# A change to a kernel

A Trainium2 kernel in raw Bass. Each change is traced through the code before it is run; then its result is given, and at the end why.

## The inputs

From the reference program:

~~~python
D_MODEL = 1024
BATCH = 1
SEQ = 256
DEPTH = 2
GRID_W = 64
CTX_LEN = 256
N_MIXERS = 2
N_MAMBA = (DEPTH + 1) // 2
N_HYENA = DEPTH // 2
DEEPNORM_ALPHA = (2 * DEPTH) ** 0.25
DEEPNORM_BETA = (8 * DEPTH) ** -0.25
LN_EPS = 1e-5
RMS_EPS = 1e-5
SSM_INNER = 2 * D_MODEL
SSM_HEAD_DIM = 64
SSM_HEADS = SSM_INNER // SSM_HEAD_DIM
SSM_GROUPS = 4
SSM_STATE = 128
SSM_CHUNK = 128
SSM_CONV = 3
SSM_CONV_DIM = SSM_INNER + 2 * SSM_GROUPS * SSM_STATE
SSM_IN_DIM = SSM_INNER + SSM_CONV_DIM + 2 * SSM_HEADS
HYENA_ORDER = 2
HYENA_SHORT = 3
HYENA_EMB = 33
HYENA_FF = 64
HYENA_INNER_MLPS = 2
HYENA_STEEP_DECAY = 0.3
HYENA_GENTLE_DECAY = 1.5
HYENA_TARGET = 1e-2
HYENA_NORM_EPS = 1e-6
PEER_HEADS = 8
PEER_NKEYS = 128
PEER_EXPERTS = PEER_NKEYS * PEER_NKEYS
PEER_DK = 256
PEER_TOPK = 16
PEER_BLOCK = 128
kernel_name = 'hybrid_ssd_hyena_peer_dit'
~~~

The reference program's inputs, by name, type and shape:

~~~text
x: float32 [1, 256, 1024]
c: float32 [1, 1024]
ctx: float32 [1, 256, 1024]
c_ctx: float32 [1024]
ada_w: float32 [2, 1024, 6144]
ada_b: float32 [2, 6144]
ln_g: float32 [2, 2, 1024]
ln_b: float32 [2, 2, 1024]
m_w_in: float32 [1, 1024, 5184]
m_conv_w: float32 [1, 3, 3, 3072]
m_conv_b: float32 [1, 3072]
m_a_log: float32 [1, 2, 32]
m_dt_bias: float32 [1, 2, 32]
m_d: float32 [1, 32]
m_norm_w: float32 [1, 2048]
m_w_out: float32 [1, 2048, 1024]
h_w_in: float32 [1, 1024, 3072]
h_conv_w: float32 [1, 3, 3072]
h_conv_b: float32 [1, 3072]
h_f_w1: float32 [1, 33, 64]
h_f_b1: float32 [1, 64]
h_f_w2: float32 [1, 2, 64, 64]
h_f_b2: float32 [1, 2, 64]
h_f_w3: float32 [1, 64, 4096]
h_freq: float32 [1, 64]
h_bias: float32 [1, 2, 1024]
h_w_out: float32 [1, 1024, 1024]
p_wq: float32 [2, 1024, 2048]
p_k1: float32 [2, 8, 128, 128]
p_k2: float32 [2, 8, 128, 128]
p_u: float32 [2, 16384, 1024]
p_v: float32 [2, 16384, 1024]
~~~

## The kernel

This version passes the check below. Parts that the changes do not touch are left out, as marked.

~~~python
import math
from contextlib import ExitStack
import concourse.bass as bass
from concourse import mybir
F32 = mybir.dt.float32
F32R = mybir.dt.float32r
U32 = mybir.dt.uint32
ACT = mybir.ActivationFunctionType
ALU = mybir.AluOpType
AX = mybir.AxisListType
P = 128
D = 1024
KD = D // P
T = 256
# ... lines 15 to 20 left out
INNER = 2 * D
HEADS = 32
HD = 64
GROUPS = 4
HPG = HEADS // GROUPS
GW = HPG * HD
XBC_CT = (INNER + 2 * GROUPS * P) // P
# ... lines 28 to 32 left out
ADA_TILES = PARTS * KD
FRONT_ROWS = 2
Z_DOTS = (2,) * 8
# ... lines 36 to 42 stand in the diff
HY_FF = 64
HY_EMB = 33
PH = 8
NK = 128
TOPK = 16
# ... lines 48 to 62 left out
V_CW, V_CB, V_NW = 0, 216, 240
V_HCW, V_HCB, V_HB, V_C, V_AB = 256, 328, 352, 368, 384
V_LAG = V_AB + DEPTH * ADA_TILES
V_LNG = V_LAG + TT
# ... lines 67 to 72 stand in the diff
SPECTRA = ((0, 256, 0), (P, 256, 0), (1024, P, 1), (512 + P, 256, 1), (1280, P, 0))
(DC_F0, DC_F1, DC_F2, DC_B1, DC_B0, DC_B3, DC_IF2, DC_IF3, DC_IB2, DC_IB3, DC_TF2, DC_TB3) = range(12)
class BankPlan:
# ... lines 76 to 78 left out
    def use(self, key, bank):
        assert key not in self.where, key
        self.where[key] = (bank, self.count[bank], 0)
        self.count[bank] += 1
# ... lines 83 to 106 left out
        self.sem, self.n = sem, 0
# ... lines 108 to 115 left out
def build_in(nc, A, out, ctx):
    sems = {}
    def sem(name):
        if name not in sems:
            sems[name] = ctx.enter_context(nc.semaphore(name))
        return sems[name]
    def sb(scope, name, shape, dt=F32):
        return scope.enter_context(nc.sbuf_tensor(name, shape, dt))
    cst = sb(ctx, "constants", [P, 7, P])
# ... lines 125 to 134 left out
    lnt = sb(ctx, "layer_norm_tmp", [P, 2, 512])
    small = sb(ctx, "layer_norm_small", [P, TT, 24])
    folded = sb(ctx, "folded_bias", [P, KD])
    banks = ctx.enter_context(nc.psum_tensor("bank", [P, 8, 512], F32))
# ... lines 139 to 144 stand in the diff
        btok = sb(s, "B_tokens", [P, 4, GROUPS * P])
        dtb = sb(s, "dt_bias", [2 * HEADS, 1])
        aneg = sb(s, "a_log_rows", [P, 2 * HEADS])
        dskip = sb(s, "d_skip_rows", [P, HEADS])
        dt_t = sb(s, "dt", [P, 4, 2 * HEADS])
        a_t = sb(s, "a", [P, 4, 2 * HEADS])
        dec = sb(s, "decays", [P, 12, HEADS])
# ... lines 152 to 154 left out
        with ExitStack() as x:
            xtok = sb(x, "x_tokens", [P, 4, INNER])
            with ExitStack() as q:
                hThi = sb(q, "mixer_input_T_hi", [P, KD, 2 * T], F32R)
                hTlo = sb(q, "mixer_input_T_lo", [P, KD, 2 * T], F32R)
# ... lines 160 to 166 stand in the diff
        with ExitStack() as x:
            sb(x, "first_x_tokens", [P, 2, INNER])
            dtw_split = sb(x, "dt_weights_split", [P, KD, P], F32R)
        with ExitStack() as x:
            sb(x, "first_x_tokens_", [P, 2, INNER])
            out_w = [sb(x, f"out_weights{j}", [P, 2, D]) for j in range(2)]
            uT = sb(x, "output_input_T", [P, TT, INNER // P, P])
            out_w += [sb(x, f"out_weights{j}", [P, 2, D]) for j in range(2, 6)]
    out_w = [bcT[:, :, :].rearrange("p a b -> p (a b)").rearrange("p (k c) -> p k c", k=2),
             btok[:, :, :].rearrange("p a b -> p (a b)").rearrange("p (k c) -> p k c", k=2)] + [w[:, :, :] for w in out_w]
    wdt = xtok[:, 1, 0:KD * 2 * HEADS].rearrange("p (k c) -> p k c", k=KD)
    dtrow = xtok[0:2 * HEADS, 1, KD * 2 * HEADS:KD * 2 * HEADS + 2 * T]
    dthi, dtlo = (dtw_split[:, :, c:c + 2 * HEADS] for c in (0, 2 * HEADS))
# ... lines 180 to 187 stand in the diff
    c_rows = [s_row[:, :], work[:, 3072:4096]]
    zs = [work[:, j * 512:(j + 1) * 512] for j in range(2)]
# ... lines 190 to 198 left out
    S2 = work[:, :].rearrange("p (a b) -> p a b", a=2)
    yv = xtok[:, 0:2, :]
    gate.append(sb(ctx, "gate2", [P, D]))
    with ExitStack() as s:
# ... lines 203 to 218 left out
        pair = sb(s, "selected_pair", [P, 2, TOPK])
# ... lines 220 to 269 left out
    plan = BankPlan()
    full = [sem(f"bank{b}_full") for b in range(8)]
    read = [sem(f"bank{b}_read") for b in range(8)]
    def plan_peer(l):
        work_, sums = (2, 0) if l else (0, 2)
# ... lines 275 to 316 left out
    for ct in range(XBC_CT):
        plan.use(("xbc", ct), ct % 4)
# ... lines 319 to 324 stand in the diff
        for g in range(GROUPS):
            plan.use(("S2", d, g), 4 + g)
    for c in range(2):
        for g in range(GROUPS):
# ... lines 329 to 384 left out
    def rows(name, b):
        return A[name][b].rearrange("p (k c) -> p k c", k=2)
# ... lines 387 to 401 left out
    def stage_ada(l, b0, b1, ring=weight_ring):
        for b in range(b0, b1):
            ada_dots[0] += 2
            place[f"ada{l}_rows", b] = ring.add(rows(f"ada_rows{l}", b), (sem("modulation_rows_used"), ada_dots[0]))
    stage("ada0", 0, [A["ada_front"][n].rearrange("p (k c) -> p k c", k=4) for n in range(2 * FRONT_PARTS)],
          lambda n: by_bank(("ada0", n // 2)) if n % 2 else by_count())
    for n in range(XBC_CT // 2):
# ... lines 409 to 415 stand in the diff
        upto = FRONT_ROWS + 4 + sum(Z_DOTS[:b + 1]) // 2
        stage_ada(0, staged, upto)
        staged = upto
    stage_ada(0, staged, staged + 4)
# ... lines 420 to 440 left out
    def wait_read(eng, key, i=0):
        b, n = plan(key, i)
        eng.wait_ge(read[b], n + 1)
    def wait_full(eng, key, i=0):
        b, n = plan(key, i)
        eng.wait_ge(full[b], n + 1)
        return b
# ... lines 448 to 465 left out
    def weights_lo(eng, tt, name, hi, lo, q):
        eng.wait_ge(sem("weights_hi"), SPLIT[name] + q + 1)
        j = q % len(hi)
        tt(lo[j][:, :, :], half_block(name, q), hi[j][:, :, :].bitcast(F32), ALU.subtract).then_inc(sem("weights_lo"), 1)
# ... lines 470 to 476 left out
    def _(sp):
        for row, name in enumerate(("c", "c_ctx")):
            src = A["c"] if row == 0 else A["c_ctx"].unsqueeze(0)
            sp.dma_start(lnb[0:1, row, :], src).then_inc(sem(f"c_row{row}_in"), 16)
            if row == 0:
                sp.dma_start(vec[:], A["channel_vectors"]).then_inc(sem("vectors_in"), 16)
        def weights(n0, n1, ring=weight_ring):
            for n in range(n0, n1):
                if n >= len(ring.buffers):
                    sp.wait_ge(*ring.done[n - len(ring.buffers)])
                slot = ring.slot(n)[0]
                k = ring.blocks[n].shape[1]
                dst = ring.buffers[slot][:, :].rearrange("p (k c) -> p k c", k=k)
                sp.dma_start(dst, ring.blocks[n]).then_inc(ring.loaded[slot], 16)
        def at(*key):
            return place[key][1]
        def ln_rows(l, j):
            sp.wait_ge(sem("norms_applied"), TT * (2 * l + j))
            sp.dma_start(lnb[:, 0, :], A["ln_g"][l, j].partition_broadcast(P)).then_inc(sem("ln_rows_in"), 16)
            sp.dma_start(lnb[:, 1, :], A["ln_b"][l, j].partition_broadcast(P)).then_inc(sem("ln_rows_in"), 16)
        def ln_row(l):
            sp.wait_ge(sem("norms_applied"), TT * (2 * l + 1))
            sp.dma_start(lnb[0:1, 0, :], A["ln_g"][l, 1:2, :]).then_inc(sem("ln_row_in"), 16)
            sp.dma_start(lnb[0:1, 1, :], A["ln_b"][l, 1:2, :]).then_inc(sem("ln_row_in"), 16)
        def front(b):
            sp.dma_start(front_rows[b], rows("ada_rows0", b)).then_inc(sem(f"front_rows{b}_in"), 16)
        def tokens(half):
            k = slice(4 * half, 4 * half + 4)
            sp.dma_start(hT[:, k, :], A["tokens_T"].rearrange("p (k t) -> p k t", k=KD)[:, k, :]).then_inc(sem(f"tokens{half}_in"), 16)
        weights(0, 1)
        sp.dma_start(cst[:, C_ID, :], A["constants"][:, 0:P]).then_inc(sem("identity_in"), 16)
# ... lines 508 to 514 left out
        sp.dma_start(wdt, A["dt_weights"].rearrange("p (k c) -> p k c", k=KD)).then_inc(sem("dt_weights_in"), 16)
        sp.dma_start(dtb[:], A["m_dt_bias"].rearrange("o a b -> (a b) o")).then_inc(sem("dt_in"), 16)
        weights(7, 8)
# ... lines 518 to 524 stand in the diff
            (fv[:, 2:3], A["h_f_b2"][0, 1:2, :].rearrange("o f -> f o")), (fv[:, 3:4], A["h_freq"].rearrange("o f -> f o")),
# ... lines 526 to 539 stand in the diff
        sp.dma_start(hdram, hid[:, 0, :]).then_inc(sem("hidden_stored"), 16)
        weights(at("z", 7) + 1, at("ada1_rows", 6))
        def keys(l):
            sp.dma_start(kT[:, :, :], A["p_keys_T"][l].rearrange("p (r k) -> p r k", r=NROW)).then_inc(sem("keys_in"), 16)
# ... lines 544 to 555 left out
        sp.dma_start(fc[:, 0:FC_COLS], A["filter_constants"]).then_inc(sem("filter_in"), 16)
# ... lines 557 to 561 left out
        def filter_piece(m):
# ... lines 563 to 569 left out
            sp.dma_start(w3, halves(A["filter_weights"][m])).then_inc(sem("filter_weights_in"), 16)
            if o == 0:
                sp.dma_start(delta, A["decay_rates"][h * 512:(h + 1) * 512].partition_broadcast(P).rearrange("p (r c) -> p r c", r=2)).then_inc(sem("decay_rates_in"), 16)
# ... lines 573 to 581 left out
        sp.dma_start(hc[:], A["hyena_constants"]).then_inc(sem("hyena_in"), 16)
# ... lines 583 to 599 left out
    def _(pe):
        mm = nc.tensor.matmul
        def begin(key, i=0):
            b, n = plan(key, i)
            pe.wait_ge(read[b], n)
            return b
# ... lines 606 to 614 left out
        def gate_rows(l, j):
            pe.wait_ge(sem("gate_diagonals"), 2 * l + j + 1)
            diagonals = gdiag[:, :] if l else diagonal0[j]
            for h in range(2):
                b = begin(("gate", l, j, h))
                mm(ps[b][:, :], cst[:, C_ONE, :], diagonals[:, h * 512:(h + 1) * 512], start=True, stop=True).then_inc(full[b], 1)
        pe.wait_ge(sem("ones_row_set"), 1)
        for row in range(2):
            pe.wait_ge(sem("silu_c_rows"), row + 1)
            for h in range(2):
                b = begin(("c_row", row, h))
                mm(ps[b][:, :], ones_row, lnb[0:1, row, h * 512:(h + 1) * 512], start=True, stop=True).then_inc(full[b], 1)
# ... lines 627 to 665 left out
        def decay_sums():
            pe.wait_ge(sem("a_ready"), 1)
            b = begin("decay")
            F, B = slice(0, HEADS), slice(HEADS, 2 * HEADS)
            for n, terms in enumerate([
                [(C_GT, 0, F), (C_ONE, 1, F)], [(C_GT, 1, F)], [(C_GT, 2, F)],
                [(C_LT, 1, B), (C_ONE, 0, B)], [(C_LT, 0, B)], [(C_LT, 3, B)],
                [(C_LE, 2, F)], [(C_LE, 3, F)], [(C_GE, 2, B)], [(C_GE, 3, B)], [(C_ONE, 2, F)], [(C_ONE, 3, B)],
            ]):
                for j, (m, c, h) in enumerate(terms):
# ... lines 676 to 681 stand in the diff
                pe.wait_ge(sem("conv_silu"), r + 1)
                b = begin(("xT", n))
# ... lines 684 to 686 left out
        for q in range(XBC_CT):
# ... lines 688 to 690 left out
            for k in range(KD):
                if q == 0:
                    pe.wait_ge(sem("mixer_input_lo"), k + 1)
# ... lines 694 to 697 left out
                step_rows()
            elif q == 3:
# ... lines 700 to 705 stand in the diff
            chunks = (0, 1, 2) if d == 0 else (1, 0, 3)
            for n, c in enumerate(chunks):
                j = 3 * d + n
                if j:
                    pe.wait_ge(sem("x_weighted"), GROUPS + j)
# ... lines 711 to 733 left out
        def mix(i):
            c, g = divmod(i, GROUPS)
            for h in range(HPG):
# ... lines 737 to 757 stand in the diff
            for d in range(2):
                b = begin(("yoff", c, g, d))
                which, states = ("S1", S1) if c == d else ("S2", S2)
                wait_read(pe, (which, d, g))
                st = states[:, d, g * GW:(g + 1) * GW]
                mm(ps[b][:, :], ct_, st, start=True, stop=True).then_inc(full[b], 1)
# ... lines 764 to 786 left out
        def mixer_out(t, k0, k1):
            for k in range(k0, k1):
                if t == 0:
                    wait_read(pe, ("uT", k // 2))
                    pe.wait_ge(sem(f"out_weights{k // 2}_in"), 16)
# ... lines 792 to 1087 left out
    def _(pool):
        def peer(l):
            for s_ in range(PSTEPS):
                for k in range(TOPK):
# ... lines 1092 to 1098 left out
                    elif n < UVR - 2:
                        pool.wait_ge(sem("out_weights_used"), n + 2)
                    else:
                        wait_full(pool, ("mout", 3))
                    pool.indirect_dma_start(uv[slot][:, :], None, A[f"p_uv{l}"],
                                            bass.IndirectOffsetOnAxis(ap=chosen[:, s_, k:k + 1], axis=0)).then_inc(uv_loaded[slot], 16)
        pool.memset(ones_row, 1.0).then_inc(sem("ones_row_set"), 1)
        peer(0)
        phase_end(pool, 1)
        wait_full(pool, ("hout", 3))
        peer(1)
    @block.scalar
    def _(act):
        f = nc.scalar.activation
        def copy_out(key, out_, in_=None, func=ACT.Copy, **kw):
            b = wait_full(act, key)
            f(out_, ps[b][:, :] if in_ is None else in_(ps[b]), func, **kw).then_inc(read[b], 1)
        def silu_row(row):
            act.wait_ge(sem(f"c_row{row}_in"), 16)
# ... lines 1118 to 1135 left out
        def weights_hi(name, hi, q, used):
# ... lines 1137 to 1140 left out
            f(hi[q % j][:, :, :], half_block(name, q), ACT.Copy).then_inc(sem("weights_hi"), 1)
# ... lines 1142 to 1146 left out
        for k in range(KD + 2):
            if k in (0, 4):
                act.wait_ge(sem(f"tokens{k // 4}_in"), 16)
            if k < KD:
                f(hT[:, k, 0:T], hT[:, k, 0:T], ACT.Identity, scale=ada_c[:, 1, k:k + 1], bias=ada_c[:, 0, k:k + 1]).then_inc(sem("context_modulated"), 1)
            if k >= 2:
                act.wait_ge(sem("context_modulated"), k - 1)
                act.wait_ge(sem("latent_modulated"), k - 1)
                f(hThi[:, k - 2, :], hT[:, k - 2, :], ACT.Copy).then_inc(sem("mixer_input_hi"), 1)
        weights_hi("xbc", whi, 1, xbc_used)
        act.wait_ge(sem("dt_weights_in"), 16)
        f(dthi, wdt, ACT.Copy).then_inc(sem("dt_weights_hi"), 1)
        def step_exponential():
# ... lines 1160 to 1164 left out
            f(dtw[:, 1, :], dtw[:, 1, :], ACT.Exp, scale=-1.0).then_inc(sem("dt_exp"), 1)
        for q in range(XBC_CT + 2):
            if q == 2:
                act.wait_ge(sem("dt_in"), 16)
                copy_out("dt_rows", dtrow, lambda b: b[0:2 * HEADS, :], ACT.Identity, bias=dtb[:, 0:1])
            elif q == 5:
                step_exponential()
            elif q == 8:
# ... lines 1173 to 1179 stand in the diff
                b = wait_full(act, ("xbc", q))
                if q >= 3:
# ... lines 1182 to 1184 left out
                f(cacc[q % 3][:, c0:2 * T], ps[b][:, c0:2 * T], ACT.Identity, scale=conv_tap(q, 1, 1),
                  bias=vec[:, V_CB + ct:V_CB + ct + 1]).then_inc(read[b], 1)
# ... lines 1187 to 1194 left out
            if r >= 0:
# ... lines 1196 to 1199 left out
                if r in CONV_WITH_CTX:
                    n = CONV_WITH_CTX.index(r)
                    if n >= 2:
# ... lines 1203 to 1221 stand in the diff
            for d in range(2):
                if i >= 2:
                    wait_full(act, ("ydiag", *divmod(i - 2, GROUPS)))
# ... lines 1225 to 1233 stand in the diff
        def normed(g):
            for j in (2 * g, 2 * g + 1):
                b = wait_full(act, ("uT", j))
                for c in range(2):
                    ct = 2 * j + c
                    last = f(uT[:, :, ct, :], ps[b][:, c * T:(c + 1) * T].rearrange("p (t n) -> p t n", t=TT), ACT.Identity,
                             scale=vec[:, V_NW + ct:V_NW + ct + 1])
                last.then_inc(read[b], 1)
# ... lines 1242 to 1389 left out
        def hyena_block(i):
            n = HYENA_BLOCKS[i]
            b = wait_full(act, ("hu", n))
            for c in range(2):
                ct = 2 * n + c
                f(hyena_u(ct), ps[b][:, c * T:(c + 1) * T], ACT.Identity, scale=vec[:, V_HCW + 24 + ct:V_HCW + 24 + ct + 1],
                  bias=vec[:, V_HCB + ct:V_HCB + ct + 1])
# ... lines 1397 to 1421 left out
    def _(dve):
        step = Chain(sem("vector_steps"))
        V = nc.vector
        tt, ts, stt = V.tensor_tensor, V.tensor_scalar, V.scalar_tensor_tensor
        def after(n):
            dve.wait_ge(step.sem, n)
        def bc(ap, n, width):
            return ap.unsqueeze(2).to_broadcast([P, n, width])
        ada_dots_done = [0]
        def modulation_dot(l, m, row=0):
            b, half_ = divmod(m - ADA_FIRST[l], 2)
            if l == 0 and b < FRONT_ROWS:
                dve.wait_ge(sem(f"front_rows{b}_in"), 16)
                weights_ = front_rows[b][:, half_, :]
            else:
                weights_ = block_in(dve, place[f"ada{l}_rows", b])[:, half_ * D:(half_ + 1) * D]
            if ada_dots_done[0] < 2:
                for h in range(2):
                    wait_read(dve, ("c_row", row, h))
            if ada_dots_done[0]:
                dve.wait_ge(sem("modulation_rows_used"), ada_dots_done[0])
            o = ada_c if row else ada[l]
            stt(dotj[:, :], weights_, 1.0, c_rows[row], ALU.mult, ALU.mult,
                accum_out=o[:, m // KD, m % KD:m % KD + 1]).then_inc(sem("modulation_rows_used"), 1)
            ada_dots_done[0] += 1
# ... lines 1447 to 1450 left out
        def fold_gain(l, pair):
            o = KD * (2 * l + pair - 1)
            shift, scale = ada[l][:, 3 * pair, :], ada[l][:, 3 * pair + 1, :]
# ... lines 1454 to 1475 left out
        def sine_argument(j):
            b = wait_full(dve, ("hid", j))
            ts(hid[:, 1, :], ps[b][0:HY_FF, 0:T], fv[:, j:j + 1], fv[:, 3:4], ALU.add, ALU.mult).then_inc(read[b], 1)
# ... lines 1479 to 1487 left out
            ts(hid[:, 3, :], hid[:, 1, :], 3.1415925, -3.1415925, ALU.min, ALU.max).then_inc(sem("sine_argument"), 1)
# ... lines 1489 to 1494 left out
        bias = vec[:, V_AB:V_AB + 2 * KD].rearrange("p (n k) -> p n k", n=2)
        b = wait_full(dve, ("ada0_columns", 0))
        both = ps[b][:, 0:2 * KD].rearrange("p (k j) -> p k j", j=2)
        tt(ada_c[:, 0, :], both[:, :, 1], bias[:, 0, :], ALU.add).then_inc(sem("context_columns"), 1)
        tt(ada[0][:, 0, :], both[:, :, 0], bias[:, 0, :], ALU.add).then_inc(read[b], 1)
        dve.wait_ge(sem("modulation_rows_used"), ada_dots_done[0])
        stt(ada_c[:, 1, e:KD], ada_c[:, 1, e:KD], 1.0, bias[:, 1, e:KD], ALU.add, ALU.add).then_inc(sem("context_columns"), 1)
# ... lines 1502 to 1504 left out
        stt(ada_c[:, 1, 0:e], both[:, :, 1], 1.0, bias[:, 1, 0:e], ALU.add, ALU.add).then_inc(sem("context_columns"), 1)
        stt(ada[0][:, 1, 0:e], both[:, :, 0], 1.0, bias[:, 1, 0:e], ALU.add, ALU.add).then_inc(read[b], 1)
# ... lines 1507 to 1509 left out
        for k in range(KD + 3):
            if k in (0, 4):
                dve.wait_ge(sem(f"tokens{k // 4}_in"), 16)
            if k < KD:
                ts(hT[:, k, T:2 * T], hT[:, k, T:2 * T], ada[0][:, 1, k:k + 1], ada[0][:, 0, k:k + 1], ALU.mult, ALU.add).then_inc(sem("latent_modulated"), 1)
            if k >= 3:
                dve.wait_ge(sem("mixer_input_hi"), k - 2)
                tt(hTlo[:, k - 3, :], hT[:, k - 3, :], hThi[:, k - 3, :].bitcast(F32), ALU.subtract).then_inc(sem("mixer_input_lo"), 1)
        weights_lo(dve, tt, "xbc", whi, wlo, 1)
        dve.wait_ge(sem("dt_weights_hi"), 1)
        tt(dtlo, wdt, dthi.bitcast(F32), ALU.subtract).then_inc(sem("dt_weights_lo"), 1)
        def step_copy():
            b = wait_full(dve, "dt")
            V.tensor_copy(dtw[:, 0, :], ps[b][:, 0:256]).then_inc(read[b], 1)
        def step_plus_one():
            dve.wait_ge(sem("dt_exp"), 1)
            ts(dtw[:, 2, :], dtw[:, 1, :], 1.0, None, ALU.add).then_inc(sem("dt_plus_one"), 1)
# ... lines 1527 to 1539 left out
        def step_weights():
            n = step(tt(dtw[:, 3, :], dtw[:, 3, :], dtw[:, 4, :], ALU.mult))
            after(n)
            dtf = dt_t[:, :, :].rearrange("p a b -> p (a b)")
# ... lines 1544 to 1549 stand in the diff
            for j, (dc, c, d) in enumerate(cols):
                n = step(tt(wst[:, j, :], dec[:, dc, :], dt_t[:, c, d * HEADS:(d + 1) * HEADS], ALU.mult))
            after(n)
        def weigh_first(g):
# ... lines 1554 to 1556 left out
            tt(weighed[0][:, x].rearrange("p (h d) -> p h d", h=HPG), xtok[:, cols[0][1], x].rearrange("p (h d) -> p h d", h=HPG),
               bc(wst[:, 0, g * HPG:(g + 1) * HPG], HPG, HD), ALU.mult).then_inc(sem("x_weighted"), 1)
        def weigh(j):
            c = cols[j][1]
            if j == 1:
                wait_full(dve, ("xbc", XBC_CT - 1))
            elif j == 3:
                dve.wait_ge(sem("x_weighted_first_used"), 1)
            elif j == 4:
                wait_full(dve, ("S1", 0, GROUPS - 1))
            elif j == 5:
                wait_full(dve, ("S2", 0, GROUPS - 1))
            tt(weighed[j % 3].rearrange("p (h d) -> p h d", h=HEADS), xtok[:, c, :].rearrange("p (h d) -> p h d", h=HEADS),
               bc(wst[:, j, :], HEADS, HD), ALU.mult).then_inc(sem("x_weighted"), 1)
# ... lines 1571 to 1589 left out
        for q in range(XBC_CT):
            if q == 4:
                step_copy()
            elif q == 6:
# ... lines 1594 to 1599 stand in the diff
            if q == 8:
                step_sizes()
            elif q == 9:
# ... lines 1603 to 1606 left out
            for n, (i, j) in enumerate([(1, 0), (1, 2), (0, 1), (2, 1)]):
# ... lines 1608 to 1610 left out
                        grid_tap(q - 1, *corners.pop(0))
                if n == 3 and q + 2 < XBC_CT:
                    weights_lo(dve, tt, "xbc", whi, wlo, q + 2)
# ... lines 1614 to 1622 stand in the diff
            grid_tap(XBC_CT - 1, i, j)
        def later_state(d, g0, g1):
            for g in range(g0, g1):
# ... lines 1626 to 1628 left out
                n = step(tt(s2.rearrange("p (h d) -> p h d", h=HPG), S1[:, d, g * GW:(g + 1) * GW].rearrange("p (h d) -> p h d", h=HPG),
                            bc(t_, HPG, HD), ALU.mult))
                b = wait_full(dve, ("S2", d, g))
# ... lines 1632 to 1637 stand in the diff
        weigh(5)
        later_state(0, 2, GROUPS)
        later_state(1, 0, GROUPS)
        wait_full(dve, ("S1", 1, GROUPS - 1))
        wait_full(dve, ("S2", 1, GROUPS - 1))
        def heads(ap, n=HPG):
            return ap.rearrange("p (h d) -> p h d", h=n)
        def mixed(i):
            c, g = divmod(i, GROUPS)
            y, x = yv[:, c, g * GW:(g + 1) * GW], xtok[:, 2 + c, g * GW:(g + 1) * GW]
            b = wait_full(dve, ("ydiag", c, g))
            n = step(tt(heads(x), heads(x), bc(dskip[:, g * HPG:(g + 1) * HPG], HPG, HD), ALU.mult))
            tt(y, y, ps[b][:, :], ALU.add).then_inc(read[b], 1)
            after(n)
            wait_read(dve, ("ydiag", c, g))
# ... lines 1653 to 1655 left out
                dve.wait_ge(sem("scan_mixed"), 1)
            else:
# ... lines 1658 to 1668 stand in the diff
            after(n)
            wait_read(dve, ("cb", c, g))
            for d in range(2):
# ... lines 1672 to 1678 stand in the diff
                e = dec[:, (DC_IF2, DC_IB2)[d] + c, g * HPG:(g + 1) * HPG]
                o = y if d == 0 else lnt[:, 0, :]
                tt(heads(o), heads(ps[b][:, :]), bc(e, HPG, HD), ALU.mult).then_inc(read[b], 1)
# ... lines 1682 to 1688 stand in the diff
        mixed(2 * GROUPS - 1)
        modulation_bias(0, 2)
        def rms_mean(g):
            dve.wait_ge(sem("squares_summed"), TT * (g + 1))
            ts(ss[:, 8 + 2 * g:10 + 2 * g], ss[:, 2 * g:2 * g + 2], 1.0 / GW, EPS, ALU.mult, ALU.add).then_inc(sem("rms_mean"), 1)
# ... lines 1694 to 1721 left out
        def ln_stats(l, j, t, keys):
# ... lines 1723 to 1728 left out
            for h in range(2):
                b = wait_full(dve, keys[2 * t + h])
                tt(lnt[:, h, :], ps[b][:, :], gates[:, h * 512:(h + 1) * 512], ALU.mult).then_inc(read[b], 1)
# ... lines 1732 to 1740 left out
            ts(small[:, t, 14:15], small[:, t, 13:14], EPS, None, ALU.add).then_inc(sem("ln_variance"), 1)
        def ln_part(l, h):
            b = wait_full(dve, ("peer_out", l, h))
            c = slice(h * 512, (h + 1) * 512)
            tt(lnt[:, h, :], ps[b][:, :], gate[1 + l][:, c], ALU.mult).then_inc(read[b], 1)
# ... lines 1746 to 1748 left out
        def ln_variance(l):
            after(step(V.bn_aggr(small[:, 0, 12:14], small[:, 0, 0:12])))
            ts(small[:, 0, 14:15], small[:, 0, 13:14], EPS, None, ALU.add).then_inc(sem("ln_variance"), 1)
# ... lines 1752 to 2026 left out
        def order_gate(o, h):
            for c2 in (2 * h, 2 * h + 1):
# ... lines 2029 to 2043 left out
                stt(hv[:, 2 * c2:2 * c2 + 2, :], hyt, 0.5, hx[:, 8 * o + 2 * c2:8 * o + 2 * c2 + 2, :], ALU.mult, ALU.mult).then_inc(sem("order_done"), 2)
# ... lines 2045 to 2091 left out
def dft_tables(np):
# ... lines 2093 to 2100 left out
        m[0] *= 0.5
    return np.ascontiguousarray(np.concatenate(forward + twice_inverse, axis=1).astype(np.float32))
def shape_constants(np):
# ... lines 2104 to 2110 stand in the diff
    fb = np.linspace(1e-4, bands - 1, bands, dtype=f32)
    arg = (fb[:, None] * ang[None, :]).astype(f32).astype(np.float64)
    feats = np.concatenate([tl[None, :], np.cos(arg), -np.sin(arg)], axis=0).astype(f32)
# ... lines 2114 to 2119 stand in the diff
        "lag_times": np.ascontiguousarray(-tl.reshape(TT, P)),
        "decay_rates": rates.astype(f32),
# ... lines 2122 to 2125 left out
    return np.ascontiguousarray(np.concatenate([columns(given[n]) for n in (
        "m_conv_w", "m_conv_b", "m_norm_w", "h_conv_w", "h_conv_b", "h_bias", "c", "c_ctx", "ada_b", "lag_times", "ln_g", "ln_b")]).T)
# ... lines 2128 to 2172 left out
~~~

## The check

Each version is built for the chip and then run in the instruction-level simulator with its race detector on. The run must end, and the outputs must be finite and agree with the reference within bounds. A version can fail by a data race, a semaphore race, a deadlock, NaN or inf, wrong values, a read of memory that it has not written, or a refusal by the build. The simulator fills memory that was never written with NaN and refuses most reads of bytes that still belong to an earlier tile.

## Change 1, to the kernel above

~~~diff
--- before.py
+++ after.py
@@ -36,7 +36,11 @@
 CONV_TILES = (16, 17, 18, 19, 0, 1, 2, 3, 4, 5, 6, 7, 20, 21, 8, 9, 10, 11, 12, 13, 14, 15, 22, 23)
 CONV_WITH_CTX = tuple(q for q, ct in enumerate(CONV_TILES) if ct < CTX_CT)
 OUT_BLOCKS = INNER // P // 2
-CONV_DOTS = (1, 1, 2, 3, 4, 5, 6, 7)
+CONV_DOTS = tuple((1, m, q) for m, q in enumerate((1, 1, 2, 3, 4, 5, 6, 7))) + tuple((0, 2 * KD + m, q) for m, q in enumerate((11, 12, 13, 15)))
+SCAN_DOTS = KD - 4
+BIG = 1.0e30
+MASKED = 2.0 ** 100
+TINY = 2.0 ** -120
 WEIGH_FIRST = (16, 18, 20, 23)
 ORDER = 2
 HY_EPS = 1e-6
@@ -67,6 +71,7 @@
 V_LNB = V_LNG + 2 * DEPTH * KD
 V_COLS = V_LNB + 2 * DEPTH * KD
 C_ID, C_LE, C_GE, C_LT, C_GT, C_ONE, C_IOTA = range(7)
+I_QUAD, I_HEAD, I_LOW = 16, 24, 28
 H_FWD, H_INV, H_COLS = 0, 4 * P, 8 * P
 FC_WS, FC_WD, FC_W1, FC_COLS = 1536, 1664, 1792, 1920
 PIECES = 2 * ORDER
@@ -139,6 +144,8 @@
     ps = [banks[:, b, :] for b in range(8)]
     ident = cst[:, C_ID, :]
     with ExitStack() as s:
+        sums_later = sb(s, "sum_rows_later", [P, 4, 2 * T], F32R)
+    with ExitStack() as s:
         hT = sb(s, "mixer_input_T", [P, KD, 2 * T])
         bcT = sb(s, "BC_T", [P, 8, T])
         work = sb(s, "conv_work_or_state2", [P, 4096])
@@ -160,7 +167,8 @@
                 whi = [sb(q, f"weights_hi{j}", [P, KD, P], F32R) for j in range(2)]
                 wlo = [sb(q, f"weights_lo{j}", [P, KD, P], F32R) for j in range(2)]
             with ExitStack() as q:
-                aM = [sb(q, f"a_masked{j}", [P, HPG, P]) for j in range(2)]
+                quad = sb(q, "quad_rows", [P, 2 * GROUPS, P], F32R)
+                sums_first = sb(q, "sum_rows", [P, 2, 4, P], F32R)
                 EM0 = [sb(q, f"decay_times_cb{j}", [P, HPG, P]) for j in range(2)]
                 xw = [sb(q, f"x_weighted{j}", [P, INNER]) for j in range(2)]
                 S1 = sb(q, "state_ctx", [P, 2, INNER])
@@ -180,8 +188,15 @@
     dtw = lnb[:, :, :].rearrange("p a b -> p (a b)")[:, 0:1536].rearrange("p (n c) -> p n c", n=6)
     weighed = [lnb[:, :, :].rearrange("p a b -> p (a b)"), xw[0][:, :], xw[1][:, :]]
     EM = [EM0, [btok[:, 2 * d:2 * d + 2, :].rearrange("p a b -> p (a b)").rearrange("p (h b) -> p h b", h=HPG) for d in range(2)]]
-    xdt = [[xw[j][:, d * GW:(d + 1) * GW] for d in range(2)] for j in range(2)]
     cbm = hT[:, 6:8, 0:P]
+    minus_sums = hT[:, 6, P:2 * P].rearrange("p (a h) -> p a h", a=4)
+    sums_second = sums_later[:, :, 0:2 * P].rearrange("p (d a) (b t) -> p d a b t", d=2, b=2)
+    sum_rows = (sums_first[:, :, :, :].rearrange("p d (a b) t -> p d a b t", a=2), sums_second)
+    step_floor, log_steps = (hT[:, 6 + j, 0:P] for j in range(2))
+    one_or_pair = hT[:, 7, P:2 * P]
+    a_twice = lnt[:, 0, 0:2 * P].rearrange("p (n s h) -> p n s h", n=4, s=2)
+    sums, sums_rest = lnt[0:2 * HEADS, 0, :], lnt[:, 1, :]
+    sums_hi = EM0[0][0:2 * HEADS, 0:4, :].rearrange("p a b -> p (a b)").bitcast(F32R)
     front_rows = [w[:, :].rearrange("p (m c) -> p m c", m=2) for w in xw]
     ones_row = lnt[0:1, 0, 0:P]
     front_parts = [gate[p // 2][0:2, (p % 2) * 512:(p % 2 + 1) * 512] for p in range(FRONT_PARTS)]
@@ -319,6 +334,7 @@
     for n in range(CTX_CT):
         plan.use(("xT", n), 6 + n % 2)
     plan.use("decay", 4)
+    plan.use("sums", 5)
     for d in range(2):
         for g in range(GROUPS):
             plan.use(("S1", d, g), g)
@@ -409,7 +425,9 @@
         stage("xbc", n, [columns("m_in_blocks", INNER // BLK + CONV_TILES[2 * n] // 2)], lambda n: split_done("xbc", n))
         if 1 <= n < 5:
             stage_ada(1, n - 1, n)
-    stage_ada(0, FRONT_ROWS, FRONT_ROWS + 4)
+        elif 6 <= n < 8:
+            stage_ada(0, FRONT_ROWS + n - 6, FRONT_ROWS + n - 5)
+    stage_ada(0, FRONT_ROWS + 2, FRONT_ROWS + 4)
     staged = FRONT_ROWS + 4
     for b in range(8):
         stage("z", b, [columns("m_in_blocks", b)], lambda n: by_bank(("z", n)))
@@ -518,7 +536,7 @@
         sp.dma_start(cst[:, 1:7, :], A["constants"][:, P:7 * P].rearrange("p (a b) -> p a b", a=6)).then_inc(sem("constants_in"), 16)
         sp.dma_start(aneg[:], A["m_a_log"].rearrange("o a b -> (o a b)").partition_broadcast(P)).then_inc(sem("scan_rows_in"), 16)
         sp.dma_start(dskip[:], A["m_d"].rearrange("o b -> (o b)").partition_broadcast(P)).then_inc(sem("scan_rows_in"), 16)
-        weights(8, at("ada0_rows", FRONT_ROWS))
+        weights(8, at("ada0_rows", FRONT_ROWS + 2))
         sp.wait_ge(sem("mixer_input_lo"), KD)
         for dst, src in [
             (fv[:, 0:1], A["h_f_b1"].rearrange("o f -> f o")), (fv[:, 1:2], A["h_f_b2"][0, 0:1, :].rearrange("o f -> f o")),
@@ -526,14 +544,20 @@
             (fw1, A["h_f_w1"][0]), (fw2, A["h_f_w2"][0].rearrange("j a b -> a j b")), (feat, A["filter_features"]),
         ]:
             sp.dma_start(dst, src).then_inc(sem("filter_network_in"), 16)
+        sp.dma_start(one_or_pair, A["scan_constants"][:, 0:P]).then_inc(sem("scan_constants_in"), 16)
+        sp.dma_start(sums_rest[2 * HEADS:P, :], A["scan_constants"][2 * HEADS:P, P:]).then_inc(sem("scan_constants_in"), 16)
         sp.dma_start(xres[:], A["x"].rearrange("o (t p) d -> p (o t) d", p=P)).then_inc(sem("x_in"), 16)
-        weights(at("ada0_rows", FRONT_ROWS), at("z", 0))
+        weights(at("ada0_rows", FRONT_ROWS + 2), at("z", 0))
         sp.wait_ge(sem("x_weighted_first_used"), 2)
         ln_rows(0, 0)
         weights(at("z", 0), at("z", 2) + 1)
+        wait_full(sp, ("S2", 1, GROUPS - 1))
+        for b in (4, 5):
+            sp.dma_start(out_w[b], rows("m_out_blocks", b)).then_inc(sem(f"out_weights{b}_in"), 16)
         sp.wait_ge(sem("scan_mixed"), 1)
         for b in range(OUT_BLOCKS):
-            sp.dma_start(out_w[b], rows("m_out_blocks", b)).then_inc(sem(f"out_weights{b}_in"), 16)
+            if b not in (4, 5):
+                sp.dma_start(out_w[b], rows("m_out_blocks", b)).then_inc(sem(f"out_weights{b}_in"), 16)
             if b + 3 < 8:
                 weights(at("z", b + 2) + 1, at("z", b + 3) + 1)
         sp.wait_ge(sem("sine"), 3)
@@ -676,6 +700,12 @@
                     last = mm(ps[b][:, n * HEADS:(n + 1) * HEADS], cst[:, m, :], a_t[:, c, h],
                               start=(j == 0), stop=(j == len(terms) - 1))
             last.then_inc(full[b], 1)
+        def running_sums():
+            pe.wait_ge(sem("a_twice"), 1)
+            b = begin("sums")
+            for n in range(4):
+                last = mm(ps[b][0:2 * HEADS, n * P:(n + 1) * P], a_twice[:, n, :, :].rearrange("p s h -> p (s h)"), cst[:, (C_LE, C_GE)[n % 2], :], start=True, stop=True)
+            last.then_inc(full[b], 1)
         def conv_transposes(r):
             if r in CONV_WITH_CTX:
                 n = CONV_WITH_CTX.index(r)
@@ -700,6 +730,8 @@
                 step_columns()
             elif q == 12:
                 decay_sums()
+            elif q == 14:
+                running_sums()
             conv_transposes(q - 3)
         conv_transposes(XBC_CT - 3)
         for d in range(2):
@@ -737,21 +769,21 @@
                 if i == 2 * GROUPS - 1:
                     z_products(0, h // 4, 2 * (h % 4), 2 * (h % 4) + 2)
                 if h == 0:
-                    pe.wait_ge(sem("x_dt"), 2 * i + 2)
                     pe.wait_ge(sem("mixing_ready"), 2 * i + 2)
                     b = begin(("ydiag", c, g))
                 for d in range(2):
-                    last = mm(ps[b][:, h * HD:(h + 1) * HD], EM[i % 2][d][:, h, :], xdt[i % 2][d][:, h * HD:(h + 1) * HD],
+                    last = mm(ps[b][:, h * HD:(h + 1) * HD], EM[i % 2][d][:, h, :], xtok[:, 2 + c, g * GW + h * HD:g * GW + (h + 1) * HD],
                               start=(d == 0), stop=(d == 1))
             last.then_inc(full[b], 1)
         for i in range(2 * GROUPS):
             c, g = divmod(i, GROUPS)
             ct_ = bcT[:, 4 + g, c * P:(c + 1) * P]
+            if i == 0:
+                pe.wait_ge(sem("sums_split"), 1)
             for d in range(2):
-                pe.wait_ge(sem("a_masked"), 2 * i + d + 1)
                 for h in range(2):
                     b = begin(("seg", c, g, d, h))
-                    mm(ps[b][:, :], cst[:, (C_GT, C_LT)[d], :], aM[d][:, 4 * h:4 * h + 4, :].rearrange("p a b -> p (a b)"),
+                    mm(ps[b][:, :], quad[:, 2 * g + h, :], sum_rows[c][:, d, :, :, :].rearrange("p a b t -> p a (b t)"),
                        start=True, stop=True).then_inc(full[b], 1)
             b = begin(("cb", c, g))
             mm(ps[b][:, 0:P], bcT[:, g, c * P:(c + 1) * P], ct_, start=True, stop=True).then_inc(full[b], 1)
@@ -1173,7 +1205,18 @@
                 act.wait_ge(sem("dt_plus_one"), 1)
                 f(dtw[:, 3, :], dtw[:, 2, :], ACT.Ln).then_inc(sem("dt_log"), 1)
             elif q == 13:
-                copy_out("decay", dec[:, :, :].rearrange("p a b -> p (a b)"), lambda b: b[:, 0:12 * HEADS], ACT.Exp)
+                b = wait_full(act, "decay")
+                f(minus_sums.rearrange("p a h -> p (a h)"), ps[b][:, DC_IF2 * HEADS:(DC_IB3 + 1) * HEADS], ACT.Copy, scale=-1.0)
+                f(dec[:, :, :].rearrange("p a b -> p (a b)"), ps[b][:, 0:12 * HEADS], ACT.Exp).then_inc(read[b], 1)
+            elif q == 12:
+                act.wait_ge(sem("step_floor"), 1)
+                f(log_steps, step_floor, ACT.Ln).then_inc(sem("log_steps"), 1)
+                act.wait_ge(sem("a_ready"), 1)
+                f(a_twice, a_t[:, 2:4, :].rearrange("p c (d h) -> p (c d) h", d=2).unsqueeze(2).to_broadcast([P, 4, 2, HEADS]), ACT.Copy).then_inc(sem("a_twice"), 1)
+            elif q == 16:
+                copy_out("sums", sums, lambda b: b[0:2 * HEADS, :])
+            elif q == XBC_CT:
+                f(sums_hi, sums, ACT.Copy).then_inc(sem("sums_hi"), 1)
             if q < XBC_CT:
                 ct = conv_tile(q)
                 c0 = 0 if q in CONV_WITH_CTX else T
@@ -1203,19 +1246,24 @@
                         wait_full(act, ("xT", n - 2))
                     last = f(xc[n % 2], cacc[r % 3], ACT.Silu)
                 last.then_inc(sem("conv_silu"), 1)
-        def mask_a(i, d):
-            c, g = divmod(i, GROUPS)
-            for h in range(HPG):
-                hh = d * HEADS + g * HPG + h
-                last = f(aM[d][:, h, :], cst[:, (C_LE, C_GE)[d], :], ACT.Copy, scale=a_t[:, 2 + c, hh:hh + 1])
-            last.then_inc(sem("a_masked"), 1)
+        def quad_rows():
+            act.wait_ge(sem("scan_constants_in"), 32)
+            for n in range(2 * GROUPS):
+                f(quad[:, n, :], one_or_pair, ACT.Copy, scale=cst[:, C_IOTA, I_QUAD + n:I_QUAD + n + 1])
+        def sum_rows_split():
+            act.wait_ge(sem("sums_rest"), 1)
+            for c in range(2):
+                for j in range(4):
+                    last = f(sum_rows[c][:, :, j // 2, j % 2, :], sums_rest[:, c * 2 * P:(c + 1) * 2 * P].rearrange("p (d t) -> p d t", d=2),
+                             ACT.Copy, scale=cst[:, C_IOTA, I_HEAD + j:I_HEAD + j + 1])
+            last.then_inc(sem("sums_split"), 1)
         def context_states(d):
             for g in range(GROUPS):
                 copy_out(("S1", d, g), S1[:, d, g * GW:(g + 1) * GW])
-        act.wait_ge(sem("a_ready"), 1)
+        act.wait_ge(sem("scan_bias"), 1)
+        quad_rows()
         context_states(0)
-        for d in range(2):
-            mask_a(0, d)
+        sum_rows_split()
         context_states(1)
         for i in range(2 * GROUPS):
             c, g = divmod(i, GROUPS)
@@ -1225,9 +1273,11 @@
                 elif i == 1:
                     wait_full(act, ("S2", 1, GROUPS - 1))
                 for h in range(2):
-                    copy_out(("seg", c, g, d, h), EM[i % 2][d][:, 4 * h:4 * h + 4, :].rearrange("p a b -> p (a b)"), None, ACT.Exp)
-                if i + 1 < 2 * GROUPS:
-                    mask_a(i + 1, d)
+                    b = wait_full(act, ("seg", c, g, d, h))
+                    for j in range(4):
+                        hh = g * HPG + 4 * h + j
+                        last = f(EM[i % 2][d][:, 4 * h + j, :], ps[b][:, j * P:(j + 1) * P], ACT.Exp, bias=minus_sums[:, 2 * d + c, hh:hh + 1])
+                    last.then_inc(read[b], 1)
         def rms_root(g):
             act.wait_ge(sem("rms_mean"), g + 1)
             f(ss[:, 16 + 2 * g:18 + 2 * g], ss[:, 8 + 2 * g:10 + 2 * g], ACT.Sqrt).then_inc(sem("rms_root"), 1)
@@ -1544,6 +1594,13 @@
             n = step(stt(dtf, dtw[:, 0, :], 0.0, dtw[:, 3, :], ALU.max, ALU.add))
             after(n)
             stt(a_t[:, :, :], dt_t[:, :, :], -1.0, aneg[:].unsqueeze(1).to_broadcast([P, 4, 2 * HEADS]), ALU.mult, ALU.mult).then_inc(sem("a_ready"), 1)
+            dve.wait_ge(sem("mixer_input_lo"), KD)
+            ts(step_floor, dtf[:, 4 * HEADS:8 * HEADS], TINY, None, ALU.max).then_inc(sem("step_floor"), 1)
+        def scan_bias():
+            wait_read(dve, "decay")
+            dve.wait_ge(sem("log_steps"), 1)
+            m = minus_sums.rearrange("p (d c) h -> p d c h", d=2)
+            tt(m, m, log_steps.rearrange("p (c d h) -> p d c h", c=2, d=2), ALU.add).then_inc(sem("scan_bias"), 1)
         cols = ((DC_F0, 0, 0), (DC_F1, 1, 0), (DC_F2, 2, 0), (DC_B1, 1, 1), (DC_B0, 0, 1), (DC_B3, 3, 1))
         def state_weights():
             wait_read(dve, "decay")
@@ -1594,6 +1651,7 @@
                 step_plus_one()
             elif q == 14:
                 state_weights()
+                scan_bias()
             if q in WEIGH_FIRST[:-1]:
                 weigh_first(WEIGH_FIRST.index(q))
             wait_read(dve, ("xbc", q))
@@ -1614,9 +1672,9 @@
                 grid_tap(q, i, j)
                 if corners:
                     grid_tap(q - 1, *corners.pop(0))
-            for m, at_tile in enumerate(CONV_DOTS):
+            for l, m, at_tile in CONV_DOTS:
                 if at_tile == q:
-                    modulation_dot(1, m)
+                    modulation_dot(l, m)
         weigh_first(GROUPS - 1)
         weigh(1)
         for i, j in [(0, 0), (0, 2), (2, 0), (2, 2)]:
@@ -1632,6 +1690,8 @@
                 after(n)
                 tt(s2, s2, ps[b][:, :], ALU.add).then_inc(read[b], 1)
         weigh(2)
+        dve.wait_ge(sem("sums_hi"), 1)
+        stt(sums_rest[0:2 * HEADS, :], sums_hi.bitcast(F32), cst[0:2 * HEADS, C_IOTA, I_LOW:I_LOW + 1], sums, ALU.mult, ALU.add).then_inc(sem("sums_rest"), 1)
         weigh(3)
         weigh(4)
         later_state(0, 0, 2)
@@ -1658,11 +1718,6 @@
                 step(last)
         for i in range(2 * GROUPS):
             c, g = divmod(i, GROUPS)
-            if i >= 2:
-                wait_full(dve, ("ydiag", *divmod(i - 2, GROUPS)))
-            for d in range(2):
-                w = dt_t[:, 2 + c, d * HEADS + g * HPG:d * HEADS + (g + 1) * HPG]
-                tt(heads(xdt[i % 2][d]), heads(xtok[:, 2 + c, g * GW:(g + 1) * GW]), bc(w, HPG, HD), ALU.mult).then_inc(sem("x_dt"), 1)
             b = wait_full(dve, ("cb", c, g))
             n = step(tt(cbm[:, 0, :], ps[b][:, 0:P], cst[:, C_LE, :], ALU.mult))
             tt(cbm[:, 1, :], ps[b][:, 0:P], cst[:, C_GE, :], ALU.mult).then_inc(read[b], 1)
@@ -1672,7 +1727,7 @@
                 for h in range(2):
                     wait_read(dve, ("seg", c, g, d, h))
                 e = EM[i % 2][d]
-                tt(e[:, :, :], e[:, :, :], cbm[:, d, :].unsqueeze(1).to_broadcast([P, HPG, P]), ALU.mult).then_inc(sem("mixing_ready"), 1)
+                stt(e[:, :, :], e[:, :, :], BIG, cbm[:, d, :].unsqueeze(1).to_broadcast([P, HPG, P]), ALU.min, ALU.mult).then_inc(sem("mixing_ready"), 1)
             y = yv[:, c, g * GW:(g + 1) * GW]
             for d in range(2):
                 b = wait_full(dve, ("yoff", c, g, d))
@@ -1682,7 +1737,8 @@
             for d in range(2):
                 wait_read(dve, ("yoff", c, g, d))
             n = step(tt(y, y, lnt[:, 0, :], ALU.add))
-            modulation_dot(0, 2 * KD + i)
+            if i % 2:
+                modulation_dot(0, 3 * KD - SCAN_DOTS + i // 2)
             after(n)
             if i:
                 mixed(i - 1)
@@ -2104,7 +2160,15 @@
     f32 = np.float32
     i = np.arange(P)
     u, t = i[:, None], i[None, :]
-    mats = [u == t, u <= t, u >= t, u < t, u > t, np.ones((P, P)), np.broadcast_to(t, (P, P))]
+    mats = [u == t, u <= t, u >= t, u < t, u > t, np.ones((P, P)), np.array(np.broadcast_to(t, (P, P)))]
+    head, low = i % HEADS, -1.0 * (i // HEADS % 2)
+    mats[-1][:, I_QUAD:I_QUAD + 2 * GROUPS] = head[:, None] // 4 == np.arange(2 * GROUPS)
+    mats[-1][:, I_HEAD:I_HEAD + 4] = head[:, None] % 4 == np.arange(4)
+    mats[-1][:, I_LOW] = low
+    mats[-1][P // 2:, I_QUAD:I_LOW] = 1.0
+    pair = np.arange(P // 2)[:, None]
+    one_or_pair = np.concatenate([np.ones((P // 2, P)), t // 2 == pair], axis=0)
+    outside = np.tile(np.concatenate([t // 2 < pair, t // 2 > pair], axis=1), (2, 2))
     tl = np.linspace(0.0, 1.0, T, dtype=f32)
     bands = (HY_EMB - 1) // 2
     ang = (f32(2.0 * math.pi) * np.arange(T, dtype=f32) / f32(T)).astype(f32)
@@ -2114,6 +2178,7 @@
     rates = np.abs(np.linspace(math.log(1e-2) / 1.5, math.log(1e-2) / 0.3, D, dtype=f32))
     return {
         "constants": np.ascontiguousarray(np.concatenate([np.asarray(m, f32) for m in mats], axis=1)),
+        "scan_constants": np.ascontiguousarray(np.concatenate([one_or_pair, -MASKED * outside], axis=1).astype(f32)),
         "hyena_constants": dft_tables(np),
         "filter_constants": filter_tables(np),
         "filter_features": np.ascontiguousarray(feats),
~~~

### Trace

**Step 1. Inventory.**
- CONV_DOTS becomes triples and adds four layer-0 dots. SCAN_DOTS=4, and BIG, MASKED and TINY are new.
- Columns 16..28 of the iota plane become selectors.
- `sums_later` overlays the start of `hT`. `quad` and `sums_first` replace `aM`. `xdt` goes, and views of `hT`, `lnt` and `EM0[0]` appear.
- Bank 5 gains use "sums".
- Ring order: two `ada0` blocks move into the conv staging.
- SP: two scan-constant DMAs, and earlier loads of `out_w[4]` and `out_w[5]`.
- PE: `running_sums`, seg from `quad`, ydiag from `xtok`.
- ACT: logarithm, doubled a, minus sums, sum copies, quad rows, split rows, biased Exp.
- DVE: floor, scan bias, low part, min with BIG, no `x_dt`, four scan dots.
- Host tables follow.

**Step 2. Space.** `aM` took 2 x 8 x 128 x 4 = 8192 bytes. `quad` is 8 x 128 x 4 = 4096 and `sums_first` is 4096. `EM0`, `xw` and `S1` keep their addresses. `sums_later` (8 KiB) is closed before `hT` (16 KiB) opens at the same place. There is no growth.

**Step 3. Does `sums_later` destroy live input?** The view uses `[:, :, 0:2 * P]`, so columns 0..255 of k=0..3. That is the context half, written by `f(hT[:, k, 0:T]...)`. The latent half T:2T is untouched, whatever z reads there. The other views, `step_floor`, `log_steps`, `minus_sums` and `one_or_pair`, sit in k=6,7 columns 0..255, all disjoint. Readers of the old data are the hi copy and the subtraction. `dve.wait_ge(sem("mixer_input_lo"), KD)` precedes the floor, ACT gets there through `step_floor`, and SP waits for KD itself.

**Step 4. Dot order against the ring counts.** `modulation_rows_used` counts dots, so staging must match execution. Staging gives ada1 blocks 0..3, ada0 blocks 2,3 (n=6,7), then 4,5. Dots give l=1 m=0..7 at q=1,1,2..7, l=0 m=16..19 at q=11,12,13,15, and the scan gives 3*8-4+i//2 = 20,21,22,23 at i=1,3,5,7. With m=16 in block 2, the blocks are 2,2,3,3,4,4,5,5. The orders match and the total is unchanged.

**Step 5. Can the ring stall?** The ring length is left out. ada0 block 2 follows xbc 6 and is needed at q=11; block 3 follows xbc 7 and its last dot is at q=15. Blocks xbc 8.. are needed from the lo split at q=14. With a ring of four, the slot of ada0 block 2 was last xbc 4, and xbc 11 takes that of ada0 block 3. No cycle appears. SP's cut at `FRONT_ROWS + 2` still covers every xbc block before the constants.

**Step 6. ACT and DVE at q=12.** ACT waits for `step_floor` before reading xbc 12. If `step_weights` ran on DVE after `wait_read(("xbc", 12))`, this would lock. The call is in left-out lines. Ln runs on ACT at q=8 and `step_sizes` on DVE at q=8. PE's `decay_sums` at q=12 needs `a_ready`, but that alone does not fix the place. The branch `elif q == 10:` is the natural one, and then ACT's wait is met.

**Step 7. Bank 5 and `lnt`.** `a_twice` is written at ACT q=12 and PE reads it at q=14. Four start=True matmuls write disjoint columns of one bank; each clears bits, not data, as the Trainium skill states for PSUM, and nothing accumulates. ACT copies to `sums` at q=16 after full, so overwriting `a_twice` is safe. The next user of bank 5, ("S2", 0, 1), waits for that read. Does a dot overwrite `lnt`? `dotj` is defined in left-out lines, so its place cannot be settled here.

**Step 8. `sums_hi`.** It lies in `EM0[0]`, over the old `hThi`. ACT writes it at q=24, after `wait_full(act, ("xbc", 23))` at q=23, so PE has finished with `hThi`. DVE waits for `sums_hi` before its stt, which writes rows 0..63 of `lnt[:,1]`. The DMA writes rows 64..127. Both inputs start at partition 0, so quadrants agree. ACT overwrites `EM0[0]` only after `sums_rest`. `quad` and `sums_first` are written after the conv loop, also safe.

**Step 9. Values of seg.** Columns of `sums` are n=2c+d; n%2 picks C_LE or C_GE, correctly. Rows 0..31 hold sums (low=0) and rows 32..63 sums minus hi; the F32R copies turn these into hi and lo. Selectors head//4 == 2g+h and head%4 == j pick one head. Rows 64..127 add -2^100 where t//2 is on the wrong side of the pair of u. The Exp gives exp(S_t - S_u + ln dt_u). `minus_sums` takes dec slots 6..9, ordered (d c), matching index 2*d+c; logs are regrouped from (c d h). The wrong element within a pair has a positive exponent, is bounded by BIG, and is zeroed by `cbm`. An infinity there would become BIG before the product.

**Step 10. Seg operands.** `quad` and `sum_rows` are both F32R and written by ACT as F32R. For c=1 the moving operand is [128, 2, 256] against an output of [128, 512]; both hold 512 elements per partition, within one bank. A scale pointer with Copy was used by `mask_a` before, and bias as a [P,1] pointer is legal for the `Exp` here.

**Step 11. Removed `x_dt`.** PE now reads `xtok[:, 2 + c, ...]` directly. `mixed` scales it in place, but first comes `wait_full(dve, ("ydiag", c, g))`. The first value of `xtok` reaches PE through `mixing_ready`, since DVE had already read those tokens in `weigh`. The removed `ydiag(i-2)` wait guarded `xdt`; ACT keeps its own for EM. `cbm` rewriting follows `after(n)` on a later step, so earlier stt reads are complete.

**Step 12. Early `out_w`.** Indices 4 and 5 are `out_weights2` and `out_weights3`. After `xtok` (32 KiB) comes `uT` (16 KiB) over quad, sums_first and EM0, then these two, exactly on `xw[0]` and `xw[1]`. Their last PE reads are j=4 and j=5, finished when ("S2", 1, 3) is full. `xdt` no longer lives there. The later loop skips 4 and 5, so each semaphore gets 16 once. SP's new wait needs no load that SP issues later, as the S2 products read only `btok` and `weighed`.

**Step 13. Scan constants.** The table is 128 x 640: 128 + 512 columns. Both DMAs share one semaphore, and ACT waits for the full 32. Changed iota columns 16..28 spare 0..15, which match TOPK=16; other uses of the plane are left out.

**Step 14. Weighing.** No fault was found in printed lines. What stays open is the ring length, where `dotj` lies, the place of `step_weights` and the use of the iota plane. The riskiest new access is the early DMA into `xw`, closed by `wait_full(sp, ("S2", 1, GROUPS - 1))`. The forecast is a pass.

Verdict before the run: it passes the check (chance of passing: 77 in 100).

### Result

The version passed the check. It also gave the right result on a Trainium2 chip.

## Why change 1 passed

A near version produced NaN or inf:

~~~text
NonfiniteError: dt.float32@bank_set+3200:[[4096, 128], [1, 128]]_acted has 2459 nonfinite elements, 15.008544921875%
~~~

From that version to this one (the hunks that bear on the fault; 11 others are left out):

~~~diff
--- before.py
+++ after.py
@@ -40,4 +40,6 @@
 SCAN_DOTS = KD - 4
 BIG = 1.0e30
+MASKED = 2.0 ** 100
+TINY = 2.0 ** -120
 WEIGH_FIRST = (16, 18, 20, 23)
 ORDER = 2
@@ -185,10 +189,13 @@
     weighed = [lnb[:, :, :].rearrange("p a b -> p (a b)"), xw[0][:, :], xw[1][:, :]]
     EM = [EM0, [btok[:, 2 * d:2 * d + 2, :].rearrange("p a b -> p (a b)").rearrange("p (h b) -> p h b", h=HPG) for d in range(2)]]
-    xdt = [[xw[j][:, d * GW:(d + 1) * GW] for d in range(2)] for j in range(2)]
     cbm = hT[:, 6:8, 0:P]
     minus_sums = hT[:, 6, P:2 * P].rearrange("p (a h) -> p a h", a=4)
-    a_wide = hT[:, 0:2, 0:2 * P]
-    sums, sums_rest = hT[:, 2, 0:2 * P], hT[:, 3, 0:2 * P]
-    sums_hi = EM0[0][:, 0:2, :].rearrange("p a b -> p (a b)").bitcast(F32R)
+    sums_second = sums_later[:, :, 0:2 * P].rearrange("p (d a) (b t) -> p d a b t", d=2, b=2)
+    sum_rows = (sums_first[:, :, :, :].rearrange("p d (a b) t -> p d a b t", a=2), sums_second)
+    step_floor, log_steps = (hT[:, 6 + j, 0:P] for j in range(2))
+    one_or_pair = hT[:, 7, P:2 * P]
+    a_twice = lnt[:, 0, 0:2 * P].rearrange("p (n s h) -> p n s h", n=4, s=2)
+    sums, sums_rest = lnt[0:2 * HEADS, 0, :], lnt[:, 1, :]
+    sums_hi = EM0[0][0:2 * HEADS, 0:4, :].rearrange("p a b -> p (a b)").bitcast(F32R)
     front_rows = [w[:, :].rearrange("p (m c) -> p m c", m=2) for w in xw]
     ones_row = lnt[0:1, 0, 0:P]
@@ -538,4 +545,6 @@
         ]:
             sp.dma_start(dst, src).then_inc(sem("filter_network_in"), 16)
+        sp.dma_start(one_or_pair, A["scan_constants"][:, 0:P]).then_inc(sem("scan_constants_in"), 16)
+        sp.dma_start(sums_rest[2 * HEADS:P, :], A["scan_constants"][2 * HEADS:P, P:]).then_inc(sem("scan_constants_in"), 16)
         sp.dma_start(xres[:], A["x"].rearrange("o (t p) d -> p (o t) d", p=P)).then_inc(sem("x_in"), 16)
         weights(at("ada0_rows", FRONT_ROWS + 2), at("z", 0))
@@ -771,8 +782,7 @@
                 pe.wait_ge(sem("sums_split"), 1)
             for d in range(2):
-                r = slice(d * 2 * HEADS, (d + 1) * 2 * HEADS)
                 for h in range(2):
                     b = begin(("seg", c, g, d, h))
-                    mm(ps[b][:, :], quad[r, 2 * g + h, :], csr[r, c, :, :].rearrange("p a b -> p (a b)"),
+                    mm(ps[b][:, :], quad[:, 2 * g + h, :], sum_rows[c][:, d, :, :, :].rearrange("p a b t -> p a (b t)"),
                        start=True, stop=True).then_inc(full[b], 1)
             b = begin(("cb", c, g))
@@ -1242,17 +1248,21 @@
                 last.then_inc(sem("conv_silu"), 1)
         def quad_rows():
+            act.wait_ge(sem("scan_constants_in"), 32)
             for n in range(2 * GROUPS):
-                f(quad[:, n, :], cst[:, C_ONE, :], ACT.Copy, scale=cst[:, C_IOTA, I_QUAD + n:I_QUAD + n + 1])
-        def sum_rows():
+                f(quad[:, n, :], one_or_pair, ACT.Copy, scale=cst[:, C_IOTA, I_QUAD + n:I_QUAD + n + 1])
+        def sum_rows_split():
             act.wait_ge(sem("sums_rest"), 1)
-            for j in range(4):
-                last = f(csr[:, :, j, :], sums_rest.rearrange("p (c t) -> p c t", c=2), ACT.Copy, scale=cst[:, C_IOTA, I_HEAD + j:I_HEAD + j + 1])
+            for c in range(2):
+                for j in range(4):
+                    last = f(sum_rows[c][:, :, j // 2, j % 2, :], sums_rest[:, c * 2 * P:(c + 1) * 2 * P].rearrange("p (d t) -> p d t", d=2),
+                             ACT.Copy, scale=cst[:, C_IOTA, I_HEAD + j:I_HEAD + j + 1])
             last.then_inc(sem("sums_split"), 1)
         def context_states(d):
             for g in range(GROUPS):
                 copy_out(("S1", d, g), S1[:, d, g * GW:(g + 1) * GW])
+        act.wait_ge(sem("scan_bias"), 1)
         quad_rows()
         context_states(0)
-        sum_rows()
+        sum_rows_split()
         context_states(1)
         for i in range(2 * GROUPS):
@@ -2149,8 +2162,12 @@
     u, t = i[:, None], i[None, :]
     mats = [u == t, u <= t, u >= t, u < t, u > t, np.ones((P, P)), np.array(np.broadcast_to(t, (P, P)))]
-    head, low = i % HEADS, i // HEADS % 2
+    head, low = i % HEADS, -1.0 * (i // HEADS % 2)
     mats[-1][:, I_QUAD:I_QUAD + 2 * GROUPS] = head[:, None] // 4 == np.arange(2 * GROUPS)
-    mats[-1][:, I_HEAD:I_HEAD + 4] = -1 * (head[:, None] % 4 == np.arange(4))
+    mats[-1][:, I_HEAD:I_HEAD + 4] = head[:, None] % 4 == np.arange(4)
     mats[-1][:, I_LOW] = low
+    mats[-1][P // 2:, I_QUAD:I_LOW] = 1.0
+    pair = np.arange(P // 2)[:, None]
+    one_or_pair = np.concatenate([np.ones((P // 2, P)), t // 2 == pair], axis=0)
+    outside = np.tile(np.concatenate([t // 2 < pair, t // 2 > pair], axis=1), (2, 2))
     tl = np.linspace(0.0, 1.0, T, dtype=f32)
     bands = (HY_EMB - 1) // 2
@@ -2162,4 +2179,5 @@
     return {
         "constants": np.ascontiguousarray(np.concatenate([np.asarray(m, f32) for m in mats], axis=1)),
+        "scan_constants": np.ascontiguousarray(np.concatenate([one_or_pair, -MASKED * outside], axis=1).astype(f32)),
         "hyena_constants": dft_tables(np),
         "filter_constants": filter_tables(np),
~~~

The easiest break is the unused triangle. If `Exp` receives S_t - S_u unmasked, then, since a is negative, the wrong side has a positive exponent that grows with distance. The kernel before change 1 masked first: `mask_a` zeroed a before summing.

The new version keeps it finite in the matmul. Rows 64..127 of `quad` come from `one_or_pair`, those of `sum_rows` from `-MASKED * outside`, so -2^100 is added wherever t lies in a pair on the wrong side of u, and `Exp` gives 0. Only the neighbour inside a pair stays unmasked, one step's exponent, and `cbm` zeroes it.

The near version contracted only sum rows (`quad[r, 2 * g + h, :]` with `csr[r, c, :, :]`) and already defined `BIG`, whose one printed use is the `min` after the `Exp`; the `min` line itself is not among the hunks shown. Its message names a 128 x 128 read at offset 3200 with row step 4096: likely bank 6, columns 128 to 255, the j=1 slice of a seg `Exp`. 2459 of 16384 is the stated 15.0085 percent, fewer than the 8128 wrong-side elements, as fits only distant pairs overflowing. The deciding rule comes from the message: the `_acted` value itself must be finite, so a later `min` comes too late. `TINY` likewise keeps `Ln` from a zero step; no run shows that failure.

The trace in hindsight. Step 9 decided it by tracing the -2^100 term, but then leaned on a wrong safety net: "An infinity there would become BIG before the product". The near version, which already defined `BIG` for that `min`, failed on the activation result itself, and the `min` comes after that result. Also in step 9, "has a positive exponent" is not assured: the exponent is minus one a plus ln dt, and ln dt is negative for dt below 1. The recounted space, dot order, overlays and table shape in steps 2, 4, 8, 12 and 13 hold. Step 6 guessed the place of `step_weights`, step 5 the ring length, and step 7 left `dotj` open, step 13 other iota uses. The pass settles these for this build in the simulator, and the given chip result was right too.

To carry over. When a change moves a triangular mask from before an exponential to after it, bound the exponent over the discarded triangle too: a clamp after the `Exp` does not satisfy a check on the activation's own result.
